# A change to a kernel

A Trainium2 kernel in Tile for eight cores. Each change is traced through the code before it is run; then its result is given, and at the end why.

## The inputs

From the reference program:

~~~python
D_MODEL = 2048
BATCH = 1
SEQ = 256
DEPTH = 1
CHUNK = 64
MIX_WIDTH = D_MODEL
CONV_CH = MIX_WIDTH // 2
SSM_CH = MIX_WIDTH - CONV_CH
CONV_WIDTH = 31
SSM_GROUP_WIDTH = 16
SSM_GROUPS = SSM_CH // SSM_GROUP_WIDTH
SSM_STATE = 64
IN_COLS = 2 * CONV_CH + 2 * SSM_CH
N_GROUPS = 4
EXPERTS_PER_GROUP = 8
TOP_K = 2
D_EXPERT = 512
EPS = 1e-6
kernel_name = 'hymba_conformer_s5_hmoe_trunk'
~~~

The reference program's inputs, by name, type and shape, before any split over the cores:

~~~text
x: bfloat16 [1, 256, 2048]
c: bfloat16 [1, 2048]
w_ada: bfloat16 [1, 2048, 12288]
b_ada: bfloat16 [1, 12288]
norm1_g: bfloat16 [1, 2048]
w_in: bfloat16 [1, 2048, 4096]
conv_w: bfloat16 [1, 31, 1024]
conv_b: bfloat16 [1, 1024]
conv_ln_g: bfloat16 [1, 1024]
conv_ln_b: bfloat16 [1, 1024]
ssm_a_re: bfloat16 [1, 64, 64]
ssm_a_im: bfloat16 [1, 64, 64]
ssm_b_re: bfloat16 [1, 64, 64, 16]
ssm_b_im: bfloat16 [1, 64, 64, 16]
ssm_c_re: bfloat16 [1, 64, 16, 64]
ssm_c_im: bfloat16 [1, 64, 16, 64]
ssm_d: bfloat16 [1, 1024]
ssm_log_dt: bfloat16 [1, 64]
out_norm_conv_g: bfloat16 [1, 1024]
out_norm_ssm_g: bfloat16 [1, 1024]
w_out: bfloat16 [1, 2048, 2048]
norm2_g: bfloat16 [1, 2048]
router_group_w: bfloat16 [1, 2048, 4]
router_group_b: bfloat16 [1, 4]
router_expert_w: bfloat16 [1, 4, 2048, 8]
router_expert_b: bfloat16 [1, 4, 8]
exp_w_gate: bfloat16 [1, 4, 8, 2048, 512]
exp_w_up: bfloat16 [1, 4, 8, 2048, 512]
exp_w_down: bfloat16 [1, 4, 8, 512, 2048]
final_norm_g: bfloat16 [2048]
~~~

## The kernel

This version passes the check below. Parts that the changes do not touch are left out, as marked.

~~~python
import numpy as np
import ml_dtypes
import concourse.bass as bass
import concourse.tile as tile
from concourse import mybir
BF = mybir.dt.bfloat16
F32 = mybir.dt.float32
ALU = mybir.AluOpType
AF = mybir.ActivationFunctionType
AX = mybir.AxisListType
RG = [list(range(8))]
ALL8 = ("core_a", "core_b", "hbm")
EPS = 1e-6
MAGIC = 12582912.0
HOOK = None
def input_shard_spec():
    return {
        "conv_w": (None, None, ALL8),
        "conv_b": (None, ALL8),
        "conv_ln_g": (None, ALL8),
        "conv_ln_b": (None, ALL8),
        "ssm_a_re": (None, ALL8, None),
# ... lines 23 to 35 left out
def _const_table():
    q = np.arange(128)
    ident = np.eye(128)
# ... lines 39 to 42 left out
    iota = np.tile(np.arange(256)[None, :], (128, 1))
# ... lines 44 to 47 left out
    return np.concatenate(
        [ident, upper, ones, same_i, gmask, e2, e8, iota], axis=1
    ).astype(ml_dtypes.bfloat16)
def kernel(tc, ins, outs):
    nc = tc.nc
    V, S, T, G, SP = nc.vector, nc.scalar, nc.tensor, nc.gpsimd, nc.sync
    pid = nc.partition_id()
    out = outs[0]
    def dump(name, ap):
        if HOOK is not None:
            HOOK(nc, name, ap)
    stream = []
    def wload(o, i, depth=3):
        d = SP.dma_start(out=o, in_=i)
        if len(stream) >= depth:
            tc.add_manual_dep(
                d.ins,
                stream[-depth].ins.name,
                mybir.DependencyInfo(mybir.DependencyClass.Sync, mybir.DependencyReason.DATA),
                reason="stream window",
            )
        stream.append(d)
        return d
    with (
        tc.tile_pool(name="big", bufs=1) as big,
        tc.tile_pool(name="mo", bufs=1) as mo,
        tc.tile_pool(name="mid", bufs=1) as mid,
        tc.tile_pool(name="ps", bufs=1, space=bass.MemoryType.PSUM) as pp,
    ):
        K1 = 1024
        where = {}
        def put(pool, base, items):
            off = base
            for nm, kb in items:
                where[nm] = (pool, int(off))
                off += int(kb * 1024)
            return off
        put(big, 96.25 * K1, [("tab", 8), ("magT", 4), ("pa", 4), ("pb", 4), ("pc", 4), ("pd", 4), ("st1", 2), ("BT", 1), ("bb", 0.75)])
        put(big, 80 * K1, [("g2row", 1)])
        put(big, 64 * K1, [("rre", 4), ("rim", 4)])
        for a, b in (("rnd", "pa"), ("junk", "pb"), ("diag", "pc"), ("q1", "pa"), ("q2", "pb"), ("q3", "pc"), ("q4", "pd"), ("bm", "pd")):
            where[a] = where[b]
        put(mo, 0, [("wo", 8), ("Y", 16), ("XG", 8), ("LG", 2.5), ("dg", 8)])
        where["ypart"] = where["wo"]
        where["xg"] = where["dg"]
        put(mo, 8 * K1, [("sgm0", 2), ("sgm1", 2), ("hm0", 1), ("hm1", 1), ("hmT", 2), ("yE0", 2), ("yE1", 2), ("Sel", 1), ("SelW", 1), ("SWT", 1)])
        end = put(mo, 42.5 * K1, [("zp", 1.25), ("zz", 2), ("u", 1), ("gt", 1), ("sgt", 1), ("valB", 1), ("th", 1), ("yv", 1), ("gt2", 1), ("ys4", 1), ("yc2", 1), ("yhs", 1), ("yhc", 1), ("vr", 2)])
        end = max(end, put(mo, 42.5 * K1, [("t1", 2), ("t2", 2), ("x1T", 2), ("x1gT", 2), ("sqx", 2), ("x1gb", 1), ("x1gt", 1), ("x1t", 2), ("rB0", 1), ("rB1", 1), ("xoT", 1)]))
        end = max(end, put(mo, 42.5 * K1, [("ysl", 8), ("O", 8)]))
        end = put(mo, end, [("x1F", 2)])
        where["stq1"] = where["th"]
        where["stq0"] = where["valB"]
        where["x2"] = where["sgm0"]
        where["sq2"] = where["sgm1"]
        where["of"] = where["hm0"]
        def at(shape, dt, name):
            pool, off = where[name]
            return pool.tile(shape, dt, name=name, offset=off)
        def bank(i, shape, dt=F32, name=None):
            return pp.tile(shape, dt, tag=f"bank{i}", name=name or f"bank{i}")
        ct = mid.tile([46, 128], BF, name="ct")
        SP.dma_start(out=ct[0:16, :], in_=ins["c"][0].rearrange("(k p) -> k p", p=128))
        cst_d = nc.inline_tensor(_const_table(), name="cst_table")
        cst = mid.tile([128, 7 * 128 + 256], BF, name="cst")
        SP.dma_start(out=cst[:], in_=cst_d[:, :])
        ident, upper, ones, same_i, gmask, e2, e8 = [cst[:, 128 * i : 128 * (i + 1)] for i in range(7)]
        iota = cst[:, 896:1152]
        b6 = ins["b_ada"][0].rearrange("(m d) -> m d", m=6)
        ada6 = ins["w_ada"][0].rearrange("(k p) (m d) -> p k m d", p=128, m=6)
        def load_ada(m, kb):
            t = big.tile([128, 16, 256], BF, name=f"wada{m}", offset=int(kb * K1))
            for hh in range(2):
                wload(t[:, 8 * hh : 8 * hh + 8, :], ada6[:, 8 * hh : 8 * hh + 8, m, bass.ds(pid * 256, 256)])
            return t
        wada = [load_ada(0, 16)]
        for m in range(6):
            SP.dma_start(
                out=ct[16 + 2 * m : 18 + 2 * m, :],
                in_=b6[m, bass.ds(pid * 256, 256)].rearrange("(b c) -> b c", b=2),
            )
        SP.dma_start(out=ct[28:44, :], in_=ins["norm1_g"][0].rearrange("(k p) -> k p", p=128))
        SP.dma_start(out=ct[44:46, :], in_=ins["norm2_g"][0, bass.ds(pid * 256, 256)].rearrange("(b c) -> b c", b=2))
        wada += [load_ada(1, 24)]
        rt = mid.tile([45, 128], BF, name="rt")
        SP.dma_start(out=rt[0:31, :], in_=ins["conv_w"][0])
        for i, nm in enumerate(["conv_b", "conv_ln_g", "conv_ln_b", "out_norm_conv_g", "out_norm_ssm_g", "ssm_d"]):
            SP.dma_start(out=rt[31 + i : 32 + i, :], in_=ins[nm][:, :])
        SP.dma_start(out=rt[37:41, :], in_=ins["ssm_a_re"][0].rearrange("(b g) p -> b (g p)", b=4))
        SP.dma_start(out=rt[41:45, :], in_=ins["ssm_a_im"][0].rearrange("(b g) p -> b (g p)", b=4))
        ldr = mid.tile([1, 8], BF, name="ldr")
        SP.dma_start(out=ldr[:], in_=ins["ssm_log_dt"][:, :])
        xt = big.tile([128, 2, 2048], BF, name="xt", offset=64 * K1)
        xs = ins["x"][0].rearrange("(b p) d -> p b d", p=128)
        wload(xt[:, 0, :], xs[:, 0, :])
        bts = mid.tile([128, 2, 4, 16], BF, name="bts")
        cts = mid.tile([128, 2, 2, 64], BF, name="cts")
        for i, nm in enumerate(["ssm_b_re", "ssm_b_im"]):
            SP.dma_start(out=bts[:, i], in_=ins[nm][0].rearrange("(b g) p h -> (g p) b h", b=4))
        for i, nm in enumerate(["ssm_c_re", "ssm_c_im"]):
            SP.dma_start(out=cts[:, i, 0, :], in_=ins[nm][0].rearrange("g h p -> (g h) p"))
        wload(xt[:, 1, :], xs[:, 1, :])
        win = big.tile([128, 16, 4, 128], BF, name="win", offset=0)
        wi = ins["w_in"][0].rearrange("(k p) (f d) -> p k f d", p=128, f=4)
        for f in (2, 0, 1, 3):
            wload(win[:, :, f, :], wi[:, :, f, bass.ds(pid * 128, 128)])
        wada += [load_ada(m, 32 + 8 * (m - 2)) for m in range(2, 6)]
        wo = at([128, 16, 256], BF, "wo")
        wov = ins["w_out"][0].rearrange("(k p) c -> p k c", p=128)
        for hh in (1, 0):
            wload(wo[:, 8 * hh : 8 * hh + 8, :], wov[:, 8 * hh : 8 * hh + 8, bass.ds(pid * 256, 256)])
        fr = mid.tile([72, 2, 256], BF, name="fr")
        SP.dma_start(out=fr[64:72, 0, :], in_=ins["final_norm_g"][:].rearrange("(r c) -> r c", r=8))
        SP.dma_start(out=fr[64:72, 1, :], in_=b6[5].rearrange("(r c) -> r c", r=8))
        RWb = mid.tile([128, 2, 36], BF, name="RWb")
        SP.dma_start(out=RWb[:, :, 0:4], in_=ins["router_group_w"][0, bass.ds(pid * 256, 256), :].rearrange("(b p) g -> p b g", p=128))
        for g in range(4):
            SP.dma_start(
                out=RWb[:, :, 4 + 8 * g : 12 + 8 * g],
                in_=ins["router_expert_w"][0, g, bass.ds(pid * 256, 256), :].rearrange("(b p) e -> p b e", p=128),
            )
        brow = mid.tile([1, 36], BF, name="brow")
        SP.dma_start(out=brow[:, 0:4], in_=ins["router_group_b"][:, :])
        SP.dma_start(out=brow[:, 4:36], in_=ins["router_expert_b"][:, :, :].rearrange("o g e -> o (g e)"))
        xo = mid.tile([128, 2, 256], BF, name="xo")
        SP.dma_start(out=xo[:], in_=xs[:, :, bass.ds(pid * 256, 256)])
        nhalf = mid.tile([128, 1], F32, name="nhalf")
        G.memset(nhalf[:], -0.5)
        def rsq(o, i):
            G.tensor_tensor(o, i, nhalf[:].to_broadcast([128, i.shape[-1]]), ALU.pow)
        identf = mid.tile([128, 128], F32, name="identf")
        V.tensor_copy(identf[:], ident)
        onesf = mid.tile([128, 128], F32, name="onesf")
        V.memset(onesf[:], 1.0)
        samef = mid.tile([128, 128], F32, name="samef")
        V.tensor_copy(samef[:], same_i)
        e2f = mid.tile([80, 128], F32, name="e2f")
        V.tensor_copy(e2f[64:80, :], e2[64:80, :])
        ev1 = mid.tile([128, 8, 4], F32, name="ev1")
        EV = mid.tile([128, 512], F32, name="EV")
        ev2 = EV[0:8, :]
        evq = EV[32:40, :].rearrange("r (i t) -> r i t", i=2)
        evg2 = EV[64:80, 0:256]
        evk = EV[96:104, 0:36]
        evsh = mid.tile([128, 8, 2], F32, name="evsh")
        Y = at([128, 2, 8, 512], BF, "Y")
        XG = at([128, 8, 512], BF, "XG")
        LG = at([128, 8, 74], F32, "LG")
        x1F = at([128, 2, 256], F32, "x1F")
        cctx = tc.collective(
            replica_groups=RG,
            shared_outs=[ev1[:], ev2, evsh[:], evg2, evk, evq, Y[:], XG[:], LG[:], x1F[:]],
            sems=8,
        )
        cc = cctx.__enter__()
        def bcast(sem, pairs, acquire, **kw):
            inc = 0
            for o, i, pat in pairs:
                inc += cc.remote_dma_broadcast_einops(o, i, remote_sem=cc.sems[sem], repeat=pat, **kw)
            cc.wait_inc(cc.sems[sem], inc, acquire=acquire)
        psc = bank(7, [128, 16], BF, "psc")
        T.transpose(psc[:], ct[0:16, :], ident[0:16, 0:16])
        cT = mid.tile([128, 46], F32, name="cT")
        V.tensor_copy(cT[:, 0:16], psc[:])
        th16 = mid.tile([128, 16], F32, name="th16")
        S.activation(th16[:], cT[:, 0:16], AF.Tanh, scale=0.5)
        V.tensor_scalar(th16[:], th16[:], 0.5, 0.5, ALU.mult, ALU.add)
        V.tensor_mul(th16[:], th16[:], cT[:, 0:16])
        chl = mid.tile([128, 16, 2], BF, name="chl")
        V.tensor_copy(chl[:, :, 0], th16[:])
        V.tensor_sub(chl[:, :, 1], th16[:], chl[:, :, 0])
        def colmods(ps, m):
            for b in range(2):
                for k in range(16):
                    T.matmul(ps[:, b, :], wada[m][:, k, 128 * b : 128 * b + 128], chl[:, k, :], start=k == 0, stop=k == 15)
        mods = mid.tile([128, 5, 2], F32, name="mods")
        psm = bank(7, [128, 2, 2, 2], F32, "psm")
        for m in range(2):
            colmods(psm[:, m], m)
        psc2 = bank(6, [128, 46], BF, "psc2")
        T.transpose(psc2[:], ct[:], ident[0:46, 0:46])
        V.tensor_copy(cT[:, 16:46], psc2[:, 16:46])
        bcol = cT[:, 16:28].rearrange("p (m b) -> p m b", b=2)
        n2g = cT[:, 44:46]
        V.tensor_tensor(mods[:, 0:2], psm[:, :, :, 0], bcol[:, 0:2], ALU.add)
        V.tensor_tensor(mods[:, 0:2], mods[:, 0:2], psm[:, :, :, 1], ALU.add)
        bcast(0, [(ev1[:], mods[:, 0:2].rearrange("p m b -> p (m b)"), "R p f -> S p R f")], [ev1[:]])
        gs = mid.tile([128, 16], F32, name="gs")
        V.tensor_scalar(gs[:].rearrange("p (r b) -> p r b", b=2), ev1[:, :, 2:4], 1.0, None, ALU.add)
        V.tensor_mul(gs[:], gs[:], cT[:, 28:44])
        dump("ev1", ev1[:])
        ssx = mid.tile([128, 2], F32, name="ssx")
        junk = at([128, 2048], BF, "junk")
        for b in range(2):
            S.activation(junk[:], xt[:, b, :], AF.Square, accum_out=ssx[:, b : b + 1])
        V.tensor_scalar(ssx[:], ssx[:], 1.0 / 2048, EPS, ALU.mult, ALU.add)
        rsq(ssx[:], ssx[:])
        diag = at([128, 2, 128], F32, "diag")
        for b in range(2):
            V.tensor_scalar(diag[:, b, :], identf[:], ssx[:, b : b + 1], None, ALU.mult)
        psr = bank(6, [128, 256], F32, "psr")
        T.matmul(psr[:], onesf[:], diag[:].rearrange("p b t -> p (b t)"), start=True, stop=True)
        rb = mid.tile([128, 256], F32, name="rb")
        V.tensor_copy(rb[:], psr[:])
        xT = big.tile([128, 16, 256], BF, name="xT", offset=72 * K1)
        for k4 in range(4):
            pst = bank(4 + k4 % 2, [128, 4, 2, 128], BF, "pst")
            for kk in range(4):
                for b in range(2):
                    k = 4 * k4 + kk
                    T.transpose(pst[:, kk, b, :], xt[:, b, 128 * k : 128 * k + 128], ident)
            (V.tensor_copy if k4 % 2 else S.copy)(xT[:, 4 * k4 : 4 * k4 + 4, :], pst[:].rearrange("p k b t -> p k (b t)"))
        psq = bank(7, [128, 45], BF, "psq")
        T.transpose(psq[:], rt[:], ident[0:45, 0:45])
        pr_ = mid.tile([128, 45], F32, name="pr_")
        V.tensor_copy(pr_[:], psq[:])
        psl = bank(7, [128, 8], F32, "psl")
        T.matmul(psl[:], ones[0:1, :], ldr[:], start=True, stop=True)
        sm = mid.tile([128, 24, 4], F32, name="sm")
        ldt, dtv, lr, li, mag, f0, cs, sn, nr, ni, den, fre, fim, t0, t1, t2 = [sm[:, i, :] for i in range(16)]
        V.tensor_copy(ldt[0:64], psl[0:64, 0::2])
        V.tensor_copy(ldt[64:128], psl[64:128, 1::2])
        lr = pr_[:, 37:41]
        li = pr_[:, 41:45]
        S.activation(dtv, ldt, AF.Exp)
        V.tensor_mul(t0, lr, dtv)
        S.activation(mag, t0, AF.Exp)
        V.tensor_mul(t0, li, dtv)
        V.tensor_scalar(t0, t0, 1.0 / (2 * np.pi), None, ALU.mult)
        V.tensor_scalar(t1, t0, MAGIC, MAGIC, ALU.add, ALU.subtract)
        V.tensor_sub(f0, t0, t1)
        tab = at([128, 2, 4, 256], F32, "tab")
        for b in range(4):
            V.tensor_scalar(tab[:, 0, b, :], iota, f0[:, b : b + 1], 0.25, ALU.mult, ALU.add)
            V.tensor_scalar(tab[:, 1, b, :], iota, f0[:, b : b + 1], None, ALU.mult)
        tabf = tab[:].rearrange("p s b t -> p (s b t)")
        for hh in range(2):
            rnd = at([128, 1024], F32, "rnd")
            V.tensor_scalar(rnd[:], tabf[:, 1024 * hh : 1024 * hh + 1024], MAGIC, MAGIC, ALU.add, ALU.subtract)
            V.tensor_sub(tabf[:, 1024 * hh : 1024 * hh + 1024], tabf[:, 1024 * hh : 1024 * hh + 1024], rnd[:])
        S.activation(tabf, tabf, AF.Sin, scale=6.283185)
        cosT = tab[:, 0].rearrange("p b t -> p (b t)")
        sinT = tab[:, 1].rearrange("p b t -> p (b t)")
        magT = at([128, 4, 256], F32, "magT")
        for b in range(4):
            V.tensor_scalar(magT[:, b, :], onesf[:, 0:1].to_broadcast([128, 256]), mag[:, b : b + 1], None, ALU.mult)
            V.memset(magT[:, b, 0:1], 0.0)
        V.tensor_mul(nr, mag, tab[:, 0, :, 1])
        V.tensor_scalar(nr, nr, 1.0, None, ALU.subtract)
        V.tensor_mul(ni, mag, tab[:, 1, :, 1])
        V.tensor_mul(t0, lr, lr)
        V.tensor_mul(t1, li, li)
        V.tensor_add(den, t0, t1)
        V.reciprocal(den, den)
        V.tensor_mul(t0, nr, lr)
        V.tensor_mul(t1, ni, li)
        V.tensor_add(t0, t0, t1)
        V.tensor_mul(fre, t0, den)
        V.tensor_mul(t0, ni, lr)
        V.tensor_mul(t1, nr, li)
        V.tensor_sub(t0, t0, t1)
        V.tensor_mul(fim, t0, den)
        bb = at([128, 3, 4, 16], F32, "bb")
        def fb(ap):
            return ap.unsqueeze(2).to_broadcast([128, 4, 16])
        V.tensor_tensor(bb[:, 0], bts[:, 0], fb(fre), ALU.mult)
        V.tensor_tensor(bb[:, 2], bts[:, 1], fb(fim), ALU.mult)
        V.tensor_sub(bb[:, 0], bb[:, 0], bb[:, 2])
        V.tensor_tensor(bb[:, 1], bts[:, 1], fb(fre), ALU.mult)
        V.tensor_tensor(bb[:, 2], bts[:, 0], fb(fim), ALU.mult)
        V.tensor_add(bb[:, 1], bb[:, 1], bb[:, 2])
        gm4 = gmask.rearrange("p (b g h) -> p b g h", b=4, g=2)
        bm = at([128, 4, 2, 16], F32, "bm")
        BT = at([128, 2, 128], F32, "BT")
        for i in range(2):
            V.tensor_tensor(bm[:], bb[:, i].unsqueeze(2).to_broadcast([128, 4, 2, 16]), gm4, ALU.mult)
            psb = bank(7, [128, 128], F32, "psb")
            T.transpose(psb[:], bm[:].rearrange("p b g h -> p (b g h)"), identf[:])
            V.tensor_copy(BT[:, i, :], psb[:])
        V.tensor_copy(cts[:, :, 1, :], cts[:, :, 0, :])
        CT = mid.tile([128, 3, 128], F32, name="CT")
        for i in range(2):
            psb = bank(7, [128, 128], BF, "psb2")
            T.transpose(psb[:], cts[:, i].rearrange("p a q -> p (a q)"), ident)
            if i == 0:
                V.tensor_tensor(CT[:, i, :], psb[:], gmask, ALU.mult)
            else:
                V.scalar_tensor_tensor(CT[:, i, :], psb[:], -1.0, gmask, ALU.mult, ALU.mult)
        V.tensor_scalar(CT[:, 2, :], CT[:, 0, :], -1.0, None, ALU.mult)
        dg = at([128, 31, 128], BF, "dg")
        for k in range(31):
            V.tensor_scalar(dg[:, k, :], ident, pr_[:, k : k + 1], 0.5, ALU.mult, ALU.mult)
        zp = at([128, 2, 286], BF, "zp")
        V.memset(zp[:, :, 0:30], 0.0)
        gsc = mid.tile([128, 2], F32, name="gsc")
        V.tensor_scalar(gsc[:, 0:1], pr_[:, 34:35], 0.5, None, ALU.mult)
        V.tensor_scalar(gsc[:, 1:2], pr_[:, 35:36], 0.25, None, ALU.mult)
        hT = big.tile([128, 16, 2, 258], BF, name="hT", offset=80 * K1)
        hsh = hT[:, :, :, 256].rearrange("p (r b) a -> p r b a", b=2)
        V.tensor_copy(hsh[:, :, :, 0], ev1[:, :, 0:2])
        V.tensor_tensor(hsh[:, :, :, 1], ev1[:, :, 0:2], hsh[:, :, :, 0], ALU.subtract)
        psp = [bank(i, [128, 257], F32, f"psp{i}") for i in range(4)]
        def pmm(f, k):
            for a in range(2):
                T.matmul(psp[f][:], win[:, k, f, :], hT[:, k, a, 0:257], start=k == 0 and a == 0, stop=k == 15 and a == 1)
        for k in range(16):
            S.activation(hT[:, k, 0, 0:256], xT[:, k, :], AF.Copy, scale=gs[:, k : k + 1])
            V.scalar_tensor_tensor(hT[:, k, 1, 0:256], xT[:, k, :], gs[:, k : k + 1], hT[:, k, 0, 0:256], ALU.mult, ALU.subtract)
            for f in (2, 0):
                pmm(f, k)
        bp = mid.tile([128, 4], F32, name="bp")
        def pbias(f, scale=None):
            if scale is None:
                V.tensor_copy(bp[:, f : f + 1], psp[f][:, 256:257])
            else:
                V.tensor_scalar(bp[:, f : f + 1], psp[f][:, 256:257], scale, None, ALU.mult)
            return bp[:, f : f + 1]
        u = at([128, 256], F32, "u")
        V.tensor_tensor(u[:], psp[2][:, 0:256], rb[:], ALU.mult)
        V.tensor_scalar(u[:], u[:], pbias(2), None, ALU.add)
        dump("u", u[:])
        bu = [bank(4 + b, [128, 2, 256], F32, f"bu{b}") for b in range(4)]
        for i in range(2):
            for b in range(4):
                sl = slice(32 * b, 32 * b + 32)
                T.matmul(bu[b][:, i, :], BT[sl, i, :], u[sl, :], start=True, stop=True, tile_position=(32 * b, 0))
        for k in range(16):
            pmm(1, k)
        valB = at([128, 256], F32, "valB")
        V.tensor_tensor(valB[:], psp[0][:, 0:256], rb[:], ALU.mult)
        V.tensor_scalar(valB[:], valB[:], pbias(0), None, ALU.add)
        th = at([128, 256], F32, "th")
        V.tensor_tensor(th[:], psp[1][:, 0:256], rb[:], ALU.mult)
        S.activation(th[:], th[:], AF.Tanh, scale=0.5, bias=pbias(1, 0.5))
        V.scalar_tensor_tensor(valB[:], th[:], 1.0, valB[:], ALU.add, ALU.mult)
# ... lines 382 to 385 left out
        sgt = at([128, 256], F32, "sgt")
        V.tensor_tensor(sgt[:], psp[3][:, 0:256], rb[:], ALU.mult)
        S.activation(sgt[:], sgt[:], AF.Tanh, scale=0.5, bias=pbias(3, 0.5))
        psz = bank(0, [128, 256], F32, "psz")
# ... lines 390 to 392 left out
        zz = at([128, 2, 256], F32, "zz")
# ... lines 394 to 405 left out
        for b in range(4):
# ... lines 407 to 412 left out
            V.tensor_tensor(pd[:, cl], sinT[:, cl], br, ALU.mult)
            V.tensor_tensor(pc_[:, cl], pc_[:, cl], pd[:, cl], ALU.subtract)
        rre = at([128, 1024], F32, "rre")
        rim = at([128, 1024], F32, "rim")
        mgf = magT[:].rearrange("p b t -> p (b t)")
        V.tensor_tensor_scan(rre[:], mgf, pa[:], 0.0, ALU.mult, ALU.add)
        V.tensor_tensor_scan(rim[:], mgf, pc_[:], 0.0, ALU.mult, ALU.add)
# ... lines 420 to 424 left out
        psy = bank(1, [128, 256], F32, "psy")
        for n, (i, j) in enumerate(((0, 0), (1, 2), (2, 1), (3, 1))):
            for b in range(4):
                sl = slice(32 * b, 32 * b + 32)
                T.matmul(psy[sl, :], CT[:, j, sl], q[i][:, 256 * b : 256 * b + 256], start=n == 0, stop=n == 3, tile_position=(0, 32 * b))
        yv = at([128, 256], F32, "yv")
        V.scalar_tensor_tensor(yv[:], u[:], pr_[:, 36:37], psy[:], ALU.mult, ALU.add)
        dump("yv", yv[:])
        gt = at([128, 256], F32, "gt")
# ... lines 434 to 440 left out
        dump("ys", ys4[:])
        def send_half(i, y, hlname, sqname, sem):
            hl = at([128, 2, 256], BF, hlname)
            sq = at([128, 256], F32, sqname)
            S.activation(hl[:, 0, :], y[:], AF.Copy, scale=gsc[:, i : i + 1])
            V.scalar_tensor_tensor(hl[:, 1, :], y[:], gsc[:, i : i + 1], hl[:, 0, :], ALU.mult, ALU.subtract)
            S.activation(sq[:], y[:], AF.Square, scale=(0.5, 0.25)[i])
            ps = bank(3, [1, 256], F32, "psq2")
            T.matmul(ps[:], onesf[:, 0:1], sq[:], start=True, stop=True)
            st = at([1, 256], F32, f"stq{i}")
            V.tensor_copy(st[:], ps[:])
            bcast(
                sem,
                [(Y[:, i], hl[:].rearrange("p a t -> p (a t)"), "R p f -> S p R f"), (evq[:, i, :], st[:], "R p f -> S (R p) f")],
                [Y[:, i], evq[:, i, :]],
            )
        send_half(1, ys4, "yhs", "gt2", 2)
        psB = bank(2, [128, 512], F32, "psB")
        T.matmul(psB[:], onesf[0:8, :], ev2, start=True, stop=True)
        vr = at([128, 2, 256], F32, "vr")
        V.tensor_scalar(vr[:, 0, :], psB[:, 0:256], 1.0 / 1024, None, ALU.mult)
        V.tensor_tensor(zz[:, 0, :], zz[:, 0, :], vr[:, 0, :], ALU.subtract)
        V.tensor_tensor(vr[:, 0, :], vr[:, 0, :], vr[:, 0, :], ALU.mult)
        V.tensor_scalar(vr[:, 1, :], psB[:, 256:512], 1.0 / 1024, EPS, ALU.mult, ALU.add)
        V.tensor_tensor(vr[:, 1, :], vr[:, 1, :], vr[:, 0, :], ALU.subtract)
        rsq(vr[:, 1, :], vr[:, 1, :])
        V.tensor_tensor(zz[:, 0, :], zz[:, 0, :], vr[:, 1, :], ALU.mult)
        V.tensor_scalar(zz[:, 0, :], zz[:, 0, :], pr_[:, 32:33], pr_[:, 33:34], ALU.mult, ALU.add)
        S.activation(zz[:, 1, :], zz[:, 0, :], AF.Tanh, scale=0.5)
        yc2 = at([128, 256], F32, "yc2")
        V.scalar_tensor_tensor(yc2[:], zz[:, 1, :], 1.0, zz[:, 0, :], ALU.add, ALU.mult)
        dump("yc", yc2[:])
        send_half(0, yc2, "yhc", "gt2", 3)
        psm3 = bank(1, [128, 3, 2, 2], F32, "psm3")
        for m in range(3):
            colmods(psm3[:, m], 2 + m)
        V.tensor_tensor(mods[:, 2:5], psm3[:, :, :, 0], bcol[:, 2:5], ALU.add)
        V.tensor_tensor(mods[:, 2:5], mods[:, 2:5], psm3[:, :, :, 1], ALU.add)
        gate1, sh2, sc2 = [mods[:, 2 + i, :] for i in range(3)]
        psg2 = bank(0, [2, 256], F32, "psg2")
        for k in range(16):
            T.matmul(psg2[:], chl[:, k, :], wada[5][:, k, :], start=k == 0, stop=k == 15)
        g2row = at([2, 256], F32, "g2row")
        S.copy(g2row[:], psg2[:])
        g2c = mid.tile([128, 2], F32, name="g2c")
        V.scalar_tensor_tensor(g2c[:], sc2, 1.0, n2g, ALU.add, ALU.mult)
        RWf = mid.tile([128, 2, 36], F32, name="RWf")
        V.tensor_copy(RWf[:], RWb[:])
        psk = bank(0, [1, 36], F32, "psk")
        for c in range(2):
            T.matmul(psk[:], sh2[:, c : c + 1], RWf[:, c, :], start=c == 0, stop=c == 1)
        krow = mid.tile([1, 36], F32, name="krow")
        V.scalar_tensor_tensor(krow[:], brow[:], 0.125, psk[:], ALU.mult, ALU.add)
        bcast(
            4,
# ... lines 496 to 502 left out
        psf = bank(0, [128, 2, 256], F32, "psf")
        T.matmul(psf[:].rearrange("p m c -> p (m c)"), e8[64:72, :], fr[64:72].rearrange("r m c -> r (m c)"), start=True, stop=False, tile_position=(64, 0))
        T.matmul(psf[:, 1, :], e2f[64:80, :], evg2, start=False, stop=True, tile_position=(64, 0))
        gfg2 = mid.tile([128, 2, 256], F32, name="gfg2")
        S.copy(gfg2[:], psf[:])
        gfF, gate2F = gfg2[:, 0, :], gfg2[:, 1, :]
        psk2 = bank(0, [128, 36], F32, "psk2")
        T.matmul(psk2[:], onesf[96:104, :], evk, start=True, stop=True, tile_position=(96, 0))
        kB = mid.tile([128, 36], F32, name="kB")
        V.tensor_copy(kB[:], psk2[:])
        xoT = at([128, 2, 256], BF, "xoT")
        psx = bank(1, [128, 2, 2, 128], BF, "psx")
        for c in range(2):
            for b in range(2):
                T.transpose(psx[:, c, b, :], xo[:, b, 128 * c : 128 * c + 128], ident)
        V.tensor_copy(xoT[:], psx[:].rearrange("p c b t -> p c (b t)"))
        t12 = [None, None]
        for i in (1, 0):
            psB2 = bank(4 + i, [128, 256], F32, "psB2")
            T.matmul(psB2[:], onesf[32:40, :], evq[:, i, :], start=True, stop=True, tile_position=(32, 0))
            rB = at([128, 256], F32, f"rB{i}")
            V.tensor_scalar(rB[:], psB2[:], 1.0 / 1024, EPS, ALU.mult, ALU.add)
            rsq(rB[:], rB[:])
            acc = bank(2 + i, [128, 2, 256], F32, "acc")
            for c in range(2):
                for k in range(8):
                    for a in range(2):
                        T.matmul(acc[:, c, :], wo[:, 8 * i + k, 128 * c : 128 * c + 128], Y[:, i, k, 256 * a : 256 * a + 256], start=k == 0 and a == 0, stop=k == 7 and a == 1)
            t12[i] = at([128, 2, 256], F32, "t2" if i else "t1")
            V.tensor_tensor(t12[i][:], acc[:], rB[:].unsqueeze(1).to_broadcast([128, 2, 256]), ALU.mult)
        V.tensor_tensor(t12[0][:], t12[0][:], t12[1][:], ALU.add)
        x1T = at([128, 2, 256], F32, "x1T")
        x1gT = at([128, 2, 256], F32, "x1gT")
        sqx = at([128, 2, 256], F32, "sqx")
        x1gb = at([128, 2, 256], BF, "x1gb")
        for c in range(2):
            V.scalar_tensor_tensor(x1T[:, c, :], t12[0][:, c, :], gate1[:, c : c + 1], xoT[:, c, :], ALU.mult, ALU.add)
            V.tensor_scalar(x1gT[:, c, :], x1T[:, c, :], g2c[:, c : c + 1], None, ALU.mult)
            S.activation(x1gb[:, c, :], x1T[:, c, :], AF.Copy, scale=g2c[:, c : c + 1])
        S.activation(sqx[:], x1T[:], AF.Square)
        dump("x1T", x1T[:])
        pslg = bank(4, [128, 2, 37], F32, "pslg")
        for b in range(2):
            for c in range(2):
                T.matmul(pslg[:, b, 0:36], x1gT[:, c, 128 * b : 128 * b + 128], RWf[:, c, :], start=c == 0, stop=c == 1)
            for c in range(2):
                T.matmul(pslg[:, b, 36:37], sqx[:, c, 128 * b : 128 * b + 128], onesf[:, 0:1], start=c == 0, stop=c == 1)
        lgo = mid.tile([128, 74], F32, name="lgo")
        V.tensor_copy(lgo[:], pslg[:].rearrange("p b e -> p (b e)"))
        bcast(5, [(LG[:], lgo[:], "R p f -> S p R f")], [LG[:]])
        psxg = bank(5, [128, 2, 2, 128], BF, "psxg")
        for b in range(2):
            for c in range(2):
                T.transpose(psxg[:, b, c, :], x1gb[:, c, 128 * b : 128 * b + 128], ident)
        x1gt = at([128, 512], BF, "x1gt")
        S.copy(x1gt[:], psxg[:].rearrange("p b c t -> p (b c t)"))
        bcast(6, [(XG[:], x1gt[:], "R p f -> S p R f")], [XG[:]])
        psx1 = bank(6, [128, 2, 2, 128], F32, "psx1")
        for b in range(2):
            for c in range(2):
                T.transpose(psx1[:, b, c, :], x1T[:, c, 128 * b : 128 * b + 128], identf[:])
        x1t = at([128, 512], F32, "x1t")
        S.copy(x1t[:], psx1[:].rearrange("p b c t -> p (b c t)"))
        inc = cc.remote_dma_broadcast_einops(x1F[:].rearrange("p b c -> p (b c)"), x1t[:], remote_sem=cc.sems[7], rearrange="R (S i) f -> S (R i) f", sizes={"i": 16})
        cc.wait_inc(cc.sems[7], inc, acquire=[x1F[:]])
        cctx.__exit__(None, None, None)
        dump("x1F", x1F[:])
        wg, wu = {}, {}
        def load_gu(src, g, slot, nm):
            t = big.tile([128, 16, 512], BF, name=nm, offset=16 * K1 * slot)
            sv = src[0, g, 0].rearrange("(k p) f -> p k f", p=128)
            for qq in range(4):
                wload(t[:, 4 * qq : 4 * qq + 4, :], sv[:, 4 * qq : 4 * qq + 4, :])
            return t
# ... lines 577 to 584 left out
        lgs = mid.tile([128, 2, 37], F32, name="lgs")
        V.tensor_reduce(out=lgs[:].rearrange("p b e -> p (b e)"), in_=LG[:].rearrange("p r f -> p f r"), axis=AX.X, op=ALU.add)
        rs2 = mid.tile([128, 2], F32, name="rs2")
        V.tensor_scalar(rs2[:], lgs[:, :, 36], 1.0 / 2048, EPS, ALU.mult, ALU.add)
        rsq(rs2[:], rs2[:])
        lg = mid.tile([128, 2, 36], F32, name="lg")
# ... lines 591 to 593 left out
        sc = mid.tile([128, 2, 64], F32, name="sc")
        desc = mid.tile([128, 8], F32, name="desc")
        V.tensor_scalar(desc[:], iota[:, 0:8], -1.0, 9.0, ALU.mult, ALU.add)
        def first_max(v, n, mx, eq, key):
            V.tensor_reduce(out=mx, in_=v, axis=AX.X, op=ALU.max)
            V.tensor_tensor(eq, v, mx.to_broadcast([128, 2, n]), ALU.is_equal)
            V.tensor_tensor(eq, eq, desc[:, 0:n].unsqueeze(1).to_broadcast([128, 2, n]), ALU.mult)
            V.tensor_reduce(out=key, in_=eq, axis=AX.X, op=ALU.max)
            V.tensor_tensor(eq, eq, key.to_broadcast([128, 2, n]), ALU.is_equal)
# ... lines 603 to 609 left out
        V.tensor_reduce(out=gsum, in_=gexp, axis=AX.X, op=ALU.add)
        me = mid.tile([128, 2, 4, 8], F32, name="me")
        for b in range(2):
            V.tensor_tensor(me[:, b], lg[:, b, 4:36].rearrange("p (g e) -> p g e", g=4), gone[:, b].unsqueeze(2).to_broadcast([128, 4, 8]), ALU.mult)
        V.tensor_reduce(out=esel, in_=me[:].rearrange("p b g e -> p b e g"), axis=AX.X, op=ALU.add)
# ... lines 615 to 628 left out
        cw = mid.tile([128, 2, 4], F32, name="cw")
        mk = mid.tile([128, 2, 4], F32, name="mk")
        mkr = mid.tile([128, 2, 4], F32, name="mkr")
        mkb = mid.tile([128, 2, 4], BF, name="mkb")
# ... lines 633 to 636 left out
        NS = 64
# ... lines 638 to 641 left out
        pos = mid.tile([128, 2, 4], F32, name="pos")
# ... lines 643 to 664 left out
        SWT = at([128, 2, 2, 128], BF, "SWT")
# ... lines 666 to 693 left out
        O = at([128, 2, 2048], BF, "O")
        wdv = ins["exp_w_down"][0, :, 0].rearrange("g (k p) c -> p g k c", p=128)
        wd = []
        for j in range(4):
            t = big.tile([128, 4, 4, 512], BF, name=f"wd{j}", offset=16 * K1 * j)
# ... lines 699 to 740 left out
        ss3 = mid.tile([128, 2], F32, name="ss3")
# ... lines 742 to 747 left out
        rs3 = mid.tile([128, 2], F32, name="rs3")
        V.tensor_scalar(rs3[:], psv3[:], 1.0 / 2048, EPS, ALU.mult, ALU.add)
        rsq(rs3[:], rs3[:])
        of = at([128, 2, 256], BF, "of")
# ... lines 752 to 758 left out
        SP.dma_start(out=ov[:, 0, :], in_=O[:, 0, :])
        S.dma_start(out=ov[:, 1, :], in_=O[:, 1, :])
~~~

## The check

Each version is built for the chip and then run in the instruction-level simulator with its race detector on. The run must end, and the outputs must be finite and agree with the reference within bounds. A version can fail by a data race, a semaphore race, a deadlock, NaN or inf, wrong values, a read of memory that it has not written, or a refusal by the build. The simulator fills memory that was never written with NaN and refuses most reads of bytes that still belong to an earlier tile. Tile gives a tile its slot at its first write; tiles of one tag take their slots in the order in which the code first writes them, while other ready work may be reordered; a deadlock over slots is found when the kernel is built.

## Change 1, to the kernel above

~~~diff
--- before.py
+++ after.py
@@ -92,9 +92,10 @@
         where["xg"] = where["dg"]
         put(mo, 8 * K1, [("sgm0", 2), ("sgm1", 2), ("hm0", 1), ("hm1", 1), ("hmT", 2), ("yE0", 2), ("yE1", 2), ("Sel", 1), ("SelW", 1), ("SWT", 1)])
         end = put(mo, 42.5 * K1, [("zp", 1.25), ("zz", 2), ("u", 1), ("gt", 1), ("sgt", 1), ("valB", 1), ("th", 1), ("yv", 1), ("gt2", 1), ("ys4", 1), ("yc2", 1), ("yhs", 1), ("yhc", 1), ("vr", 2)])
-        end = max(end, put(mo, 42.5 * K1, [("t1", 2), ("t2", 2), ("x1T", 2), ("x1gT", 2), ("sqx", 2), ("x1gb", 1), ("x1gt", 1), ("x1t", 2), ("rB0", 1), ("rB1", 1), ("xoT", 1)]))
+        end = max(end, put(mo, 42.5 * K1, [("t1", 2), ("t2", 2), ("x1T", 2), ("x1gT", 2), ("sqx", 2), ("x1t", 2)]))
         end = max(end, put(mo, 42.5 * K1, [("ysl", 8), ("O", 8)]))
         end = put(mo, end, [("x1F", 2)])
+        put(mo, 34.5 * K1, [("rB0", 1), ("rB1", 1), ("rb0", 1), ("rb1", 1), ("xoT", 1), ("x1gb", 1), ("x1gt", 1)])
         where["stq1"] = where["th"]
         where["stq0"] = where["valB"]
         where["x2"] = where["sgm0"]
@@ -119,57 +120,67 @@
             for hh in range(2):
                 wload(t[:, 8 * hh : 8 * hh + 8, :], ada6[:, 8 * hh : 8 * hh + 8, m, bass.ds(pid * 256, 256)])
             return t
-        wada = [load_ada(0, 16)]
-        for m in range(6):
-            SP.dma_start(
-                out=ct[16 + 2 * m : 18 + 2 * m, :],
-                in_=b6[m, bass.ds(pid * 256, 256)].rearrange("(b c) -> b c", b=2),
-            )
-        SP.dma_start(out=ct[28:44, :], in_=ins["norm1_g"][0].rearrange("(k p) -> k p", p=128))
-        SP.dma_start(out=ct[44:46, :], in_=ins["norm2_g"][0, bass.ds(pid * 256, 256)].rearrange("(b c) -> b c", b=2))
-        wada += [load_ada(1, 24)]
         rt = mid.tile([45, 128], BF, name="rt")
-        SP.dma_start(out=rt[0:31, :], in_=ins["conv_w"][0])
-        for i, nm in enumerate(["conv_b", "conv_ln_g", "conv_ln_b", "out_norm_conv_g", "out_norm_ssm_g", "ssm_d"]):
-            SP.dma_start(out=rt[31 + i : 32 + i, :], in_=ins[nm][:, :])
-        SP.dma_start(out=rt[37:41, :], in_=ins["ssm_a_re"][0].rearrange("(b g) p -> b (g p)", b=4))
-        SP.dma_start(out=rt[41:45, :], in_=ins["ssm_a_im"][0].rearrange("(b g) p -> b (g p)", b=4))
         ldr = mid.tile([1, 8], BF, name="ldr")
-        SP.dma_start(out=ldr[:], in_=ins["ssm_log_dt"][:, :])
+        bts = mid.tile([128, 2, 4, 16], BF, name="bts")
+        cts = mid.tile([128, 2, 2, 64], BF, name="cts")
+        fr = mid.tile([72, 2, 256], BF, name="fr")
+        RWb = mid.tile([128, 2, 36], BF, name="RWb")
+        brow = mid.tile([1, 36], BF, name="brow")
+        xo = mid.tile([128, 2, 256], BF, name="xo")
         xt = big.tile([128, 2, 2048], BF, name="xt", offset=64 * K1)
         xs = ins["x"][0].rearrange("(b p) d -> p b d", p=128)
-        wload(xt[:, 0, :], xs[:, 0, :])
-        bts = mid.tile([128, 2, 4, 16], BF, name="bts")
-        cts = mid.tile([128, 2, 2, 64], BF, name="cts")
+        small = [
+            (ct[16:28, :].rearrange("(m b) c -> m b c", b=2), b6[:, bass.ds(pid * 256, 256)].rearrange("m (b c) -> m b c", b=2)),
+            (ct[28:44, :], ins["norm1_g"][0].rearrange("(k p) -> k p", p=128)),
+            (ct[44:46, :], ins["norm2_g"][0, bass.ds(pid * 256, 256)].rearrange("(b c) -> b c", b=2)),
+            (rt[0:31, :], ins["conv_w"][0]),
+        ]
+        for i, nm in enumerate(["conv_b", "conv_ln_g", "conv_ln_b", "out_norm_conv_g", "out_norm_ssm_g", "ssm_d"]):
+            small.append((rt[31 + i : 32 + i, :], ins[nm][:, :]))
+        small += [
+            (rt[37:41, :], ins["ssm_a_re"][0].rearrange("(b g) p -> b (g p)", b=4)),
+            (rt[41:45, :], ins["ssm_a_im"][0].rearrange("(b g) p -> b (g p)", b=4)),
+            (ldr[:], ins["ssm_log_dt"][:, :]),
+        ]
         for i, nm in enumerate(["ssm_b_re", "ssm_b_im"]):
-            SP.dma_start(out=bts[:, i], in_=ins[nm][0].rearrange("(b g) p h -> (g p) b h", b=4))
+            small.append((bts[:, i], ins[nm][0].rearrange("(b g) p h -> (g p) b h", b=4)))
         for i, nm in enumerate(["ssm_c_re", "ssm_c_im"]):
-            SP.dma_start(out=cts[:, i, 0, :], in_=ins[nm][0].rearrange("g h p -> (g h) p"))
-        wload(xt[:, 1, :], xs[:, 1, :])
+            small.append((cts[:, i, 0, :], ins[nm][0].rearrange("g h p -> (g h) p")))
+        small += [
+            (fr[64:72, 0, :], ins["final_norm_g"][:].rearrange("(r c) -> r c", r=8)),
+            (fr[64:72, 1, :], b6[5].rearrange("(r c) -> r c", r=8)),
+            (RWb[:, :, 0:4], ins["router_group_w"][0, bass.ds(pid * 256, 256), :].rearrange("(b p) g -> p b g", p=128)),
+        ]
+        for g in range(4):
+            small.append((RWb[:, :, 4 + 8 * g : 12 + 8 * g], ins["router_expert_w"][0, g, bass.ds(pid * 256, 256), :].rearrange("(b p) e -> p b e", p=128)))
+        small += [
+            (brow[:, 0:4], ins["router_group_b"][:, :]),
+            (brow[:, 4:36], ins["router_expert_b"][:, :, :].rearrange("o g e -> o (g e)")),
+            (xo[:], xs[:, :, bass.ds(pid * 256, 256)]),
+        ]
+        def some_small(n):
+            for o, i in small[:n]:
+                SP.dma_start(out=o, in_=i)
+            del small[:n]
+        wada = [load_ada(0, 16), load_ada(1, 24)]
+        some_small(3)
+        for b in range(2):
+            for hh in range(2):
+                wload(xt[:, b, 1024 * hh : 1024 * hh + 1024], xs[:, b, 1024 * hh : 1024 * hh + 1024])
+                some_small(3)
         win = big.tile([128, 16, 4, 128], BF, name="win", offset=0)
         wi = ins["w_in"][0].rearrange("(k p) (f d) -> p k f d", p=128, f=4)
         for f in (2, 0, 1, 3):
-            wload(win[:, :, f, :], wi[:, :, f, bass.ds(pid * 128, 128)])
+            for hh in range(2):
+                wload(win[:, 8 * hh : 8 * hh + 8, f, :], wi[:, 8 * hh : 8 * hh + 8, f, bass.ds(pid * 128, 128)])
+                some_small(2)
         wada += [load_ada(m, 32 + 8 * (m - 2)) for m in range(2, 6)]
         wo = at([128, 16, 256], BF, "wo")
         wov = ins["w_out"][0].rearrange("(k p) c -> p k c", p=128)
         for hh in (1, 0):
             wload(wo[:, 8 * hh : 8 * hh + 8, :], wov[:, 8 * hh : 8 * hh + 8, bass.ds(pid * 256, 256)])
-        fr = mid.tile([72, 2, 256], BF, name="fr")
-        SP.dma_start(out=fr[64:72, 0, :], in_=ins["final_norm_g"][:].rearrange("(r c) -> r c", r=8))
-        SP.dma_start(out=fr[64:72, 1, :], in_=b6[5].rearrange("(r c) -> r c", r=8))
-        RWb = mid.tile([128, 2, 36], BF, name="RWb")
-        SP.dma_start(out=RWb[:, :, 0:4], in_=ins["router_group_w"][0, bass.ds(pid * 256, 256), :].rearrange("(b p) g -> p b g", p=128))
-        for g in range(4):
-            SP.dma_start(
-                out=RWb[:, :, 4 + 8 * g : 12 + 8 * g],
-                in_=ins["router_expert_w"][0, g, bass.ds(pid * 256, 256), :].rearrange("(b p) e -> p b e", p=128),
-            )
-        brow = mid.tile([1, 36], BF, name="brow")
-        SP.dma_start(out=brow[:, 0:4], in_=ins["router_group_b"][:, :])
-        SP.dma_start(out=brow[:, 4:36], in_=ins["router_expert_b"][:, :, :].rearrange("o g e -> o (g e)"))
-        xo = mid.tile([128, 2, 256], BF, name="xo")
-        SP.dma_start(out=xo[:], in_=xs[:, :, bass.ds(pid * 256, 256)])
+        some_small(len(small))
         nhalf = mid.tile([128, 1], F32, name="nhalf")
         G.memset(nhalf[:], -0.5)
         def rsq(o, i):
@@ -277,8 +288,8 @@
         V.tensor_sub(f0, t0, t1)
         tab = at([128, 2, 4, 256], F32, "tab")
         for b in range(4):
-            V.tensor_scalar(tab[:, 0, b, :], iota, f0[:, b : b + 1], 0.25, ALU.mult, ALU.add)
-            V.tensor_scalar(tab[:, 1, b, :], iota, f0[:, b : b + 1], None, ALU.mult)
+            G.tensor_scalar(tab[:, 0, b, :], iota, f0[:, b : b + 1], 0.25, ALU.mult, ALU.add)
+            G.tensor_scalar(tab[:, 1, b, :], iota, f0[:, b : b + 1], None, ALU.mult)
         tabf = tab[:].rearrange("p s b t -> p (s b t)")
         for hh in range(2):
             rnd = at([128, 1024], F32, "rnd")
@@ -289,8 +300,8 @@
         sinT = tab[:, 1].rearrange("p b t -> p (b t)")
         magT = at([128, 4, 256], F32, "magT")
         for b in range(4):
-            V.tensor_scalar(magT[:, b, :], onesf[:, 0:1].to_broadcast([128, 256]), mag[:, b : b + 1], None, ALU.mult)
-            V.memset(magT[:, b, 0:1], 0.0)
+            G.tensor_scalar(magT[:, b, :], onesf[:, 0:1].to_broadcast([128, 256]), mag[:, b : b + 1], None, ALU.mult)
+            G.memset(magT[:, b, 0:1], 0.0)
         V.tensor_mul(nr, mag, tab[:, 0, :, 1])
         V.tensor_scalar(nr, nr, 1.0, None, ALU.subtract)
         V.tensor_mul(ni, mag, tab[:, 1, :, 1])
@@ -335,7 +346,7 @@
         V.tensor_scalar(CT[:, 2, :], CT[:, 0, :], -1.0, None, ALU.mult)
         dg = at([128, 31, 128], BF, "dg")
         for k in range(31):
-            V.tensor_scalar(dg[:, k, :], ident, pr_[:, k : k + 1], 0.5, ALU.mult, ALU.mult)
+            (G if k % 2 else V).tensor_scalar(dg[:, k, :], ident, pr_[:, k : k + 1], 0.5, ALU.mult, ALU.mult)
         zp = at([128, 2, 286], BF, "zp")
         V.memset(zp[:, :, 0:30], 0.0)
         gsc = mid.tile([128, 2], F32, name="gsc")
@@ -455,16 +466,26 @@
                 [Y[:, i], evq[:, i, :]],
             )
         send_half(1, ys4, "yhs", "gt2", 2)
+        def row_stats(ps, lhs_rows, n, base):
+            for j in range(n):
+                T.matmul(ps[:, j : j + 1], lhs_rows[:, 128 * j : 128 * j + 128], onesf[base : base + 8, 0:1], start=True, stop=True, tile_position=(base, 0))
+        def spread(ps, dgt, vals, n):
+            V.tensor_tensor(dgt[:], identf[:].unsqueeze(1).to_broadcast([128, n, 128]), vals.unsqueeze(2).to_broadcast([128, n, 128]), ALU.mult)
+            T.matmul(ps[:], onesf[:], dgt[:].rearrange("p a t -> p (a t)"), start=True, stop=True)
+        psn1 = bank(2, [128, 4], F32, "psn1")
+        row_stats(psn1, ev2, 4, 0)
+        ms = mid.tile([128, 4], F32, name="ms")
+        msq = mid.tile([128, 2], F32, name="msq")
+        V.tensor_scalar(ms[:], psn1[:], 1.0 / 1024, None, ALU.mult)
+        V.tensor_mul(msq[:], ms[:, 0:2], ms[:, 0:2])
+        V.scalar_tensor_tensor(msq[:], ms[:, 2:4], EPS, msq[:], ALU.add, ALU.subtract)
+        rsq(ms[:, 2:4], msq[:])
+        V.scalar_tensor_tensor(ms[:, 0:2], ms[:, 0:2], -1.0, ms[:, 2:4], ALU.mult, ALU.mult)
+        dgm = at([128, 4, 128], F32, "vr")
         psB = bank(2, [128, 512], F32, "psB")
-        T.matmul(psB[:], onesf[0:8, :], ev2, start=True, stop=True)
-        vr = at([128, 2, 256], F32, "vr")
-        V.tensor_scalar(vr[:, 0, :], psB[:, 0:256], 1.0 / 1024, None, ALU.mult)
-        V.tensor_tensor(zz[:, 0, :], zz[:, 0, :], vr[:, 0, :], ALU.subtract)
-        V.tensor_tensor(vr[:, 0, :], vr[:, 0, :], vr[:, 0, :], ALU.mult)
-        V.tensor_scalar(vr[:, 1, :], psB[:, 256:512], 1.0 / 1024, EPS, ALU.mult, ALU.add)
-        V.tensor_tensor(vr[:, 1, :], vr[:, 1, :], vr[:, 0, :], ALU.subtract)
-        rsq(vr[:, 1, :], vr[:, 1, :])
-        V.tensor_tensor(zz[:, 0, :], zz[:, 0, :], vr[:, 1, :], ALU.mult)
+        spread(psB, dgm, ms[:], 4)
+        V.tensor_tensor(zz[:, 0, :], zz[:, 0, :], psB[:, 256:512], ALU.mult)
+        V.tensor_tensor(zz[:, 0, :], zz[:, 0, :], psB[:, 0:256], ALU.add)
         V.tensor_scalar(zz[:, 0, :], zz[:, 0, :], pr_[:, 32:33], pr_[:, 33:34], ALU.mult, ALU.add)
         S.activation(zz[:, 1, :], zz[:, 0, :], AF.Tanh, scale=0.5)
         yc2 = at([128, 256], F32, "yc2")
@@ -518,11 +539,16 @@
         V.tensor_copy(xoT[:], psx[:].rearrange("p c b t -> p c (b t)"))
         t12 = [None, None]
         for i in (1, 0):
+            psn2 = bank(6, [128, 2], F32, "psn2")
+            row_stats(psn2, EV[32:40, 256 * i : 256 * i + 256], 2, 32)
+            rc = mid.tile([128, 2], F32, name=f"rc{i}")
+            V.tensor_scalar(rc[:], psn2[:], 1.0 / 1024, EPS, ALU.mult, ALU.add)
+            rsq(rc[:], rc[:])
             psB2 = bank(4 + i, [128, 256], F32, "psB2")
-            T.matmul(psB2[:], onesf[32:40, :], evq[:, i, :], start=True, stop=True, tile_position=(32, 0))
-            rB = at([128, 256], F32, f"rB{i}")
-            V.tensor_scalar(rB[:], psB2[:], 1.0 / 1024, EPS, ALU.mult, ALU.add)
-            rsq(rB[:], rB[:])
+            dgr = at([128, 2, 128], F32, f"rB{i}")
+            spread(psB2, dgr, rc[:], 2)
+            rB = at([128, 256], F32, f"rb{i}")
+            S.copy(rB[:], psB2[:])
             acc = bank(2 + i, [128, 2, 256], F32, "acc")
             for c in range(2):
                 for k in range(8):
~~~

### Trace

1. Hunks in order.
 (a) Offsets: `rB0`, `rB1`, `xoT`, `x1gb`, `x1gt` and new `rb0`, `rb1` move to `mo` at 34.5 KiB; the list at 42.5 KiB shrinks, so `x1F` moves.
 (b) Loads: small DMAs collected in `small` and interleaved; the six bias loads become one into `ct[16:28, :]`; `xt` and `win` loads split in halves.
 (c) `tab`, `magT` and odd `dg` slices go to GpSimd.
 (d) Layer-norm statistics: `psn1` and `psB` in bank 2, `ms`, `msq`, and `dgm` under the name `vr`.
 (e) Output-norm statistics: `psn2` in bank 6, `rc0`/`rc1`, `dgr` under `rB{i}`, `rB` under `rb{i}`.

2. Do the offsets collide? `wo` is 0–8, `Y` 8–24, `XG` 24–32, `LG` 32–34.5, `dg` 34.5–42.5 KiB. The seven 1 KiB names fill 34.5–41.5, inside `dg` only. `dgr` is 2·128·4 = 1024 B, `rB` 256·4 = 1024 B, `xoT` and `x1gb` 2·256·2 = 1024 B, `x1gt` 512·2 = 1024 B. All fit.

3. Where does `x1F` land? The first list sums to 16.25 KiB, ending at 58.75; the shortened one ends at 54.5; `ysl` plus `O` ends at 58.5. So `x1F` occupies 58.75–60.75, past `vr` (56.75–58.75) and `O`. No overlap, and `mo` shrinks by 0.75 KiB.

4. Lifetime at 34.5 KiB: `dg` is written before the projections; its consumers are in lines left out, around `zp` and `psz`. The new names are first written after `send_half(0, ...)`. `xg` shares the place and can only be filled after `XG` has arrived, and `x1gt` is the source of that broadcast. Tile tracks each tile's accessors and releases after all of them, so these chains point forward. No slot cycle is visible.

5. Is all of `small` issued? Entries: 4 + 6 + 3 + 2 + 2 + 3 + 4 + 3 = 27. Consumption: 3, then 4×3 = 12 (15), then 8×2 would reach 31, so the list empties in the `win` loop; the final `some_small(len(small))` does nothing. `del small[:n]` beyond the end is harmless. Every tile among them is written before its first reader in program order.

6. Split loads: `xt[:, b, 1024 * hh : ...]` covers 0–1023 and 1024–2047 for both b; `win[:, 8 * hh : 8 * hh + 8, f, :]` covers k 0–7 and 8–15 for every f. The stream window waits on an earlier DMA of the same list only, so it is acyclic.

7. The merged bias load. The old code wrote `ct[16 + 2 * m : 18 + 2 * m, :]` six times, each with one partition dim. The new destination is `ct[16:28, :].rearrange("(m b) c -> m b c", b=2)`: a dim m of count 6 stepping two rows, a dim b of count 2 stepping one row, and c of 128 elements. Does b reach another partition? On the DMA side the Trainium skill's DMA page says that a non-leading SBUF dim stepping whole partitions builds and runs but mis-addresses: the partition comes from dim 0 only, and later steps run inside that partition's row.

8. Can the two dims fold into one? The source has m step 2048 (D_MODEL) and b step 128; 2·128 = 256 is not 2048, so the pair cannot merge on the DRAM side. The b dim stays. The exemption for a destination walked through a shape register is not shown by this line; the only register is the source's `pid * 256`.

9. By hand: m = 0, b = 0 writes partition 16, bytes 0–255 of `ct`. m = 0, b = 1 is meant for partition 17 but goes to partition 16 at bytes 256–511, past the row, since `ct` is [46, 128] bf16 = 256 B. m = 3 writes partition 22 and overruns there. m = 5 writes 26 and leaves 27. So rows 17, 19, 21, 23, 25, 27 get nothing, and no other line writes them.

10. Who reads those rows? `T.transpose(psc2[:], ct[:], ident[0:46, 0:46])` reads all 46, then `cT[:, 16:46]` and `bcol` feed `mods`. Unwritten rows are NaN-filled, and the `psc2` transpose passes them on to the copy into `cT[:, 16:46]`. Under a flat reading of the pattern instead, b = 1 would reach row 17 and the values would be right; that is what the line intends.

11. GpSimd operands: `G.tensor_scalar(tab[:, 0, b, :], iota, f0[:, b : b + 1], 0.25, ...)` is SBUF throughout, as are `mag`, `onesf`, `ident`, `pr_`. GpSimd is barred from PSUM only. `G.memset(magT[:, b, 0:1], 0.0)` follows its own slice's write on the same partitions, and Tile orders the pair.

12. Layer norm: `row_stats(psn1, ev2, 4, 0)` contracts [8,128] with [8,1] into column j; columns 0–1 are sums, 2–3 sums of squares. `msq` = E + EPS − mean²; `ms[:, 2:4]` becomes the reciprocal root; `ms[:, 0:2]` = −mean·rstd. `spread` gives column 128a+t = vals[t, a], so `psB[:, 256:512]` is rstd and `psB[:, 0:256]` the shift. The algebra agrees. `dgm` is 2 KiB, and N = 512 fills one bank.

13. Bank 2: `psn1` is read into `ms` before `psB` is written through `dgm`. Bank 6: `bu[2]`, then `psn2` twice, then `psx1`, each separated by its reader. `EV[32:40, 256 * i : ...]` is the same bytes as the acquired `evq[:, i, :]`; lhs and rhs both start at partition 32, matching `tile_position=(32, 0)`. Each vector instruction has one PSUM tensor input.

14. Weighing: every place but one closes. The bias load's second dim steps a whole partition, which by the stated rule overruns `ct` and leaves six rows unwritten on every schedule, read soon after by the `psc2` transpose. The doubt is whether the simulator applies the chip's reading or a flat one. The forecast is an out-of-bounds access and a read of unwritten rows, with a sizeable chance that it passes.

Verdict before the run: it reads memory that it has not written, or goes out of bounds (chance of passing: 46 in 100).

### Result

The version read memory that it had not written, or went out of bounds.

~~~text
concourse.bass_interp.WorkerFailure: Worker process crashed during simulation: 1 (exit code 1), 3 (exit code 1), 4 (exit code 1), 5 (exit code 1), 6 (exit code 1), 7 (exit code 1), 8 (exit code 1)
Worker 1 raised ValueError: ct_113: access pattern [[256, 6], [1, 256]] at element offset 2048, with 2-byte elements, spans bytes [0, 512) of each partition, counted from the tensor's first byte there, but the tensor's bytes there are [0, 256). On trn2 a run past the end does not wrap into the next partition: it lands on whatever is allocated after the tensor in the same one. Keep the access inside the tensor, or allocate one tensor that covers the whole range
(The other workers' errors are in this exception's `raised`, and on stderr.)
~~~

## Trying a fix

Steps 7 to 9 found this fault. Element offset 2048 is row 16 of `ct`; `[[256, 6], [1, 256]]` is m, then b and c joined. Its 512 bytes exceed a 256-byte row. Each m needs its own destination, whose leading dim is b.

~~~diff
--- before.py
+++ after.py
@@ -132,5 +132,8 @@
         xs = ins["x"][0].rearrange("(b p) d -> p b d", p=128)
         small = [
-            (ct[16:28, :].rearrange("(m b) c -> m b c", b=2), b6[:, bass.ds(pid * 256, 256)].rearrange("m (b c) -> m b c", b=2)),
+            (ct[16 + 2 * m : 18 + 2 * m, :], b6[m, bass.ds(pid * 256, 256)].rearrange("(b c) -> b c", b=2))
+            for m in range(6)
+        ]
+        small += [
             (ct[28:44, :], ins["norm1_g"][0].rearrange("(k p) -> k p", p=128)),
             (ct[44:46, :], ins["norm2_g"][0, bass.ds(pid * 256, 256)].rearrange("(b c) -> b c", b=2)),
~~~

Each load now writes two rows of 256 bytes through a leading dim of 2, so rows 16 to 27 are all filled. `small` grows from 27 to 32 entries; the interleaved calls take 3 + 12 + 16 = 31, and the final call issues the last, `xo`, before its readers. No space changes. The remaining risk is a second fault in the statistics or GpSimd hunks, which the crash could have hidden; their algebra and banks appear sound. Chance of passing: 85 in 100.

The patched version passed the check.

The run confirms that the patched version passes the check; it was not run on a chip. The patch cures the fault. It gives up the merging of the six bias loads, while the interleaving and the other hunks stay; the later entries of `small` are issued further back. "Each m needs its own destination" says too much: one load per b with m leading would also move between partitions through dim 0 alone.

## Why change 1 failed

The rule is on the Trainium skill's DMA page, and the message states its second half: an SBUF-side pattern takes its partition from dim 0 only, and a run past the row's end does not wrap into the next partition. Before the change, each of the six loads had two rows of `ct` as its leading dim, so only dim 0 moved between partitions.

By the same rule the load would go wrong on a chip: on partitions 16, 18, 20, 22, 24 and 26 the second 256 bytes would land on whatever follows `ct`, and rows 17 to 27 odd would get no bias. This was not run on a chip.

The trace in hindsight. The forecast was right, for the right cause. Step 7 decided it by asking whether b reaches another partition, and step 9 worked out the overrun that the run reports.

In step 8, m and b indeed cannot merge, but the conclusion "The b dim stays." does not follow. In the source b steps 128 over 128 contiguous elements, so b and c do merge, and the message shows the destination as two dims. The overrun is the same.

Step 10's read of the NaN-filled rows was not reached, since the access itself was refused. The result settles step 14's doubt: the simulator does not take the flat reading. Step 4 rested partly on left-out lines; the patched version keeps those offsets and passes.

To carry over. When several row-wise loads into an SBUF tile are merged into one DMA, check that only the first dim of the SBUF pattern moves between partitions, and compare the remaining dims' bytes with one row of the tile. Only a destination walked through a shape register may step partitions in a later dim.
